# A change to a kernel

A Trainium2 kernel in raw Bass. Each change is traced through the code before it is run; then its result is given, and at the end why.

## The inputs

From the reference program:

~~~python
D_MODEL = 1024
BATCH = 1
SEQ = 256
DEPTH = 2
GRID_W = 64
CTX_LEN = 256
DIFF_HEADS = D_MODEL // 256
DIFF_QK_DIM = 64
DIFF_V_DIM = 2 * DIFF_QK_DIM
DIFF_WIDTH = DIFF_HEADS * DIFF_V_DIM
GLA_HEADS = D_MODEL // 256
GLA_DK = 64
GLA_DV = 128
GLA_WIDTH = GLA_HEADS * GLA_DV
GLA_GATE_RANK = 16
GLA_GATE_NORMALIZER = 16.0
GLA_CHUNK = 64
MIX_WIDTH = DIFF_WIDTH + GLA_WIDTH
Q_BLOCK = 128
ROPE_THETA = 10000.0
D_FF = 2816
N_EXPERTS = 8
TOP_K = 2
N_DENSE = (DEPTH + 1) // 2
N_MOE = DEPTH // 2
N_MOD = 6
EPS = 1e-6
IN_SIZES = (2 * DIFF_HEADS * DIFF_QK_DIM, 2 * DIFF_HEADS * DIFF_QK_DIM, DIFF_WIDTH, GLA_HEADS * GLA_DK, GLA_HEADS * GLA_DK, GLA_WIDTH, GLA_WIDTH, 2 * GLA_GATE_RANK)
IN_OFFSETS = tuple(int(o) for o in np.cumsum(IN_SIZES)[:-1])
N_IN = int(sum(IN_SIZES))
kernel_name = 'hybrid_diffattn_gla_moe_dit_block'
_drawn_inputs = setup_inputs
def setup_inputs(seed: int = 0) -> dict:
    key = jax.random.key(seed)
    ks = jax.random.split(key, 24)
    f32 = jnp.float32
    nrm = lambda k, shape, s: jax.random.normal(k, shape, f32) * s
    gain = lambda k, shape: 1.0 + 0.02 * jax.random.normal(k, shape, f32)
    return {
        'x': nrm(ks[0], (BATCH, SEQ, D_MODEL), 1.0),
        'c': nrm(ks[1], (BATCH, D_MODEL), 1.0),
        'ctx': nrm(ks[2], (BATCH, CTX_LEN, D_MODEL), 1.0),
        'c_ctx': nrm(ks[3], (D_MODEL,), 1.0),
        'w_mod': nrm(ks[4], (DEPTH, D_MODEL, N_MOD * D_MODEL), 0.5 * D_MODEL ** -0.5),
        'b_mod': nrm(ks[5], (DEPTH, N_MOD * D_MODEL), 0.02),
        'g_pre_mix': gain(ks[6], (DEPTH, D_MODEL)),
        'g_post_mix': gain(ks[7], (DEPTH, D_MODEL)),
        'g_pre_ffn': gain(ks[8], (DEPTH, D_MODEL)),
        'g_post_ffn': gain(ks[9], (DEPTH, D_MODEL)),
        'w_in': nrm(ks[10], (DEPTH, D_MODEL, N_IN), D_MODEL ** -0.5),
        'gla_gate_w2': nrm(ks[11], (DEPTH, 2, GLA_GATE_RANK, GLA_HEADS * GLA_DK), GLA_GATE_RANK ** -0.5),
        'gla_gate_b': nrm(ks[12], (DEPTH, 2, GLA_HEADS * GLA_DK), 0.1),
        'diff_lambda': nrm(ks[13], (DEPTH, 4, DIFF_QK_DIM), 0.1),
        'diff_subln': gain(ks[14], (DEPTH, DIFF_V_DIM)),
        'gla_onorm': gain(ks[15], (DEPTH, GLA_DV)),
        'w_out': nrm(ks[16], (DEPTH, MIX_WIDTH, D_MODEL), MIX_WIDTH ** -0.5),
        'ffn_w1': nrm(ks[17], (N_DENSE, D_MODEL, D_FF), D_MODEL ** -0.5),
        'ffn_w3': nrm(ks[18], (N_DENSE, D_MODEL, D_FF), D_MODEL ** -0.5),
        'ffn_w2': nrm(ks[19], (N_DENSE, D_FF, D_MODEL), D_FF ** -0.5),
        'router': nrm(ks[20], (N_MOE, D_MODEL, N_EXPERTS), D_MODEL ** -0.5),
        'moe_w1': nrm(ks[21], (N_MOE, N_EXPERTS, D_MODEL, D_FF), D_MODEL ** -0.5),
        'moe_w3': nrm(ks[22], (N_MOE, N_EXPERTS, D_MODEL, D_FF), D_MODEL ** -0.5),
        'moe_w2': nrm(ks[23], (N_MOE, N_EXPERTS, D_FF, D_MODEL), D_FF ** -0.5),
    }
def setup_inputs(seed=0):
    import zlib
    import numpy as np
    out = dict(_drawn_inputs(seed))
    spreads = {}
    factors = {'g_pre_mix': 3.208,
     'g_post_mix': 4.336,
     'g_post_ffn': 5.976,
     'diff_lambda': 2.978,
     'diff_subln': 4.358,
     'gla_onorm': 3.93}
    for name, (base, spread) in spreads.items():
        noise = np.random.default_rng([zlib.crc32(name.encode()), seed]).standard_normal(out[name].shape)
        drawn = base * np.exp(spread * noise) if base else spread * noise
        out[name] = __import__('jax').numpy.asarray(drawn.astype(out[name].dtype))
    for name, factor in factors.items():
        out[name] = (out[name] * factor).astype(out[name].dtype)
    return out
~~~

## The kernel

This version passes the check below. Parts that the changes do not touch are left out, as marked.

~~~python
from contextlib import ExitStack
import concourse.bass as bass
from concourse import mybir
F32 = mybir.dt.float32
F32R = mybir.dt.float32r
I32 = mybir.dt.int32
ACT = mybir.ActivationFunctionType
ALU = mybir.AluOpType
X_AXIS = mybir.AxisListType.X
P = 128
D_MODEL, CTX, LAT, DEPTH = 1024, 256, 256, 2
T = CTX + LAT
TILES = T // P
KT = D_MODEL // P
HEADS, QK, VD = 4, 64, 128
WIDTH = HEADS * VD
RANK = 16
CHUNK = 64
D_FF = 2816
FT = D_FF // P
EXPERTS = 8
N_MOD = 6
GRID_W = 64
ROPE_THETA = 10000.0
EPS = 1e-6
LAM_INIT = (0.2, 0.35550906759096937)
UNIT = 2048
RING = 3
MOD_A = 2 * D_MODEL // 256
MOD_UNITS = N_MOD * D_MODEL // 256
IN_F, IN_K = 6, 6
OUT_UNITS = D_MODEL // 256
UP_UNITS, DOWN_UNITS = FT, FT // 2
FC = D_FF // 256
EXPERT_UNITS = 3 * FC
# ... lines 36 to 51 left out
U, N_UNITS = unit_numbers()
C_IDENT, C_TRI, C_UPPER, C_ONES, C_PERM, C_IOTA = 0, 128, 384, 512, 640, 768
C_SELB, C_SELC, C_EPS, C_DESC, N_CONST = 1024, 1280, 1282, 1283, 1296
V_C, V_CC = 0, 8
V_LAYER, V_STRIDE = 16, 66
V_GPM, V_GPF, V_SUB, V_ON, V_BMOD = 0, 8, 16, 17, 18
N_COLS = V_LAYER + DEPTH * V_STRIDE + 4
def token_tiles(l, stage):
    return range(TILES) if l == 0 or stage == "mix" else range(CTX // P, TILES)
def mod_steps(part):
    units = range(MOD_A) if part == "a" else range(MOD_A, MOD_UNITS)
    for j in units:
        yield "mod", j
        if j > units[0]:
            yield "modx", j - 1
    yield "modx", units[-1]
def is_gate(j):
    return (j // 4) in (2, 5)
def chunk_order(d):
    n = CTX // CHUNK
    return list(range(2 * n)) if d == 0 else list(range(n))[::-1] + list(range(n, 2 * n))[::-1]
# ... lines 73 to 85 left out
STEPS = expert_steps()
def attn_items(l):
    return [(h, t) for t in token_tiles(l, "out") for h in range(HEADS)]
def gla_items(l):
    return [(h, t) for t in token_tiles(l, "out") for h in range(HEADS)]
def psum_jobs():
    out = []
    for l in range(DEPTH):
# ... lines 94 to 125 left out
        else:
            out += [("H2", q) for q in range(4)] + [("LG",), ("POS",)]
    return {key: n for n, key in enumerate(out)}
JOBS = psum_jobs()
BANKS = 8
BASE = 16512
A_RAW, A_HI, A_LO = 0, 6144, 12288
A_X = 18432
A_ACTT = 22528
A_GATE = 30720
A_V, A_GV, A_GG, A_GQ, A_GK = 34816, 36864, 38912, 40960, 41984
A_GL, A_GT, A_OD, A_GLRT = 43008, 45056, 47104, 49152
A_CONST = 49664
A_COLS = A_CONST + N_CONST
A_WSM = A_COLS + N_COLS
A_GW2 = A_WSM + 576
A_AM = A_GW2 + 512
A_STAT = A_AM + 512
A_ROUTE = A_OD + 1024
A_AT, A_ATS, A_SIL = A_V, 46080, 48128
def release_points():
    at = {}
    for l in range(DEPTH):
        for j in range(MOD_UNITS):
            at[(U["mod_a", l] + j) if j < MOD_A else (U["mod_b", l] + j - MOD_A)] = ("job", JOBS["mod", l, j])
        for u in range(IN_F):
            at[U["in", l] + u] = ("job", JOBS["F", l, 2 * u + 1])
        for u in range(IN_K):
            at[U["in", l] + IN_F + u] = ("job", JOBS["K", l, u, 1])
        for u in range(OUT_UNITS):
            at[U["out", l] + u] = ("job", JOBS["Y", l, u, 1 if l == 0 else 0])
    for j in range(UP_UNITS):
        at[U["up", 0] + j] = ("job", JOBS["GU", 0, j, 1])
    for i in range(DOWN_UNITS):
        at[U["down", 0] + i] = ("tile", 2 * i + 1) if i < DOWN_UNITS - 1 else ("job", JOBS["D", 0, TILES - 1, 1])
    return at
RELEASE = release_points()
PASSES = ((0, 0), (0, 1), (1, 0))
def n_keys(t):
    return CTX if t < CTX // P else T
TURN_BANK = 3
def up_bank(c, tau):
    return c % 2 if tau == 0 else 2
def build(nc, ctx, units, x_in, ctx_in, const_in, cols_in, wsm_in, gw2_in, lam_in, rope_in, aux_in, out):
    def at(name, offset, shape, dt=F32):
        size = 1
        for s in shape[1:]:
            size *= s
        return nc.alloc_sbuf_tensor_at(name, shape, dt, offset=BASE + 4 * offset)
    stat_at = [A_STAT]
    def stat(name, n, dt=F32):
        here = stat_at[0]
        stat_at[0] += -(-n // 8) * 8
        return at(name, here, [P, n], dt)
    raw = at("raw", A_RAW, [P, RING, UNIT])
    w_hi = at("w_hi", A_HI, [P, RING, UNIT], F32R)
    w_lo = at("w_lo", A_LO, [P, RING, UNIT], F32R)
    X = at("X", A_X, [P, TILES, D_MODEL])
    act_hi = at("act_hi", A_ACTT, [P, KT, T], F32R)
    act_lo = at("act_lo", A_ACTT + 4096, [P, KT, T], F32R)
# ... lines 186 to 202 left out
    GT = at("GT", A_GT, [P, 4, T])
# ... lines 204 to 215 left out
    c_cols = at("c_cols", A_GL + 3072, [P, KT, P], F32R)
    lam_in_sb = at("lam_in_sb", A_GL, [P, DEPTH, 2, 2, QK])
    lam_prod = at("lam_prod", A_GL + 512, [P, DEPTH, 2, QK])
    mod_row = at("mod_row", A_OD, [4, 2, 256])
    mod_row_b = at("mod_row_b", A_GQ, [4, 2, 256])
# ... lines 221 to 253 left out
    row_max, neg_max, row_sum, row_inv = (at(n, stat_at[0] + 8 * i, [P, 2, 2]) for i, n in
                                          enumerate(("row_max", "neg_max", "row_sum", "row_inv")))
# ... lines 256 to 261 left out
    psum = nc.alloc_psum_tensor("psum", [P, BANKS, 512], F32)
# ... lines 263 to 266 left out
    def sem(name):
        if name not in sems:
            sems[name] = nc.alloc_semaphore(name)
        return sems[name]
    loaded, x_loaded, rope_loaded, gw2_loaded, aux_loaded, stored = (
        sem(n) for n in ("loaded", "x_loaded", "rope_loaded", "gw2_loaded", "aux_loaded", "stored"))
    arrived = [sem(f"arrived{s}") for s in range(RING)]
    hi_ready, lo_ready, units_used = sem("hi_ready"), sem("lo_ready"), sem("units_used")
    filled = sem("filled")
    emptied = [sem(f"emptied{b}") for b in range(BANKS)]
    def bank(key):
        return psum[:, JOBS[key] % BANKS, :]
    def wait_filled(eng, key):
        eng.wait_ge(filled, JOBS[key] + 1)
    def wait_copied(eng, key):
        eng.wait_ge(emptied[JOBS[key] % BANKS], JOBS[key] // BANKS + 1)
    def wait_emptied(pe, key):
        if JOBS[key] >= BANKS:
            pe.wait_ge(emptied[JOBS[key] % BANKS], JOBS[key] // BANKS)
    def wait_released(eng, n):
        kind, count = RELEASE[n]
        eng.wait_ge(filled if kind == "job" else sem("down_tiles"), count + 1)
    def esem(name, tau):
        return sem(f"e_{name}{tau}")
    def wait_expert_unit_used(eng, e, m):
        before = m < 0
        m %= EXPERT_UNITS
        for c, here in enumerate(STEPS):
            for name, unit, chunk in (("half", here.get("up", (-1,))[0], c), ("up", here.get("up", (-1,))[-1], c),
                                      ("down", here.get("down", -1), c - 2)):
                if unit == m:
                    for tau in range(2):
                        eng.wait_ge(esem(name, tau), (e + (0 if before else 1)) * FC + (chunk + 1))
    def both(eng, many, work, signals):
        work(0)
        with eng.If(many):
            work(1)
            eng.nop()
        with eng.Else():
            for name, count in signals:
                eng.sem_inc(esem(name, 1), count)
    rt = stat("rt", 12)
    assert BASE + 4 * stat_at[0] <= nc.sbuf_usable_end, stat_at[0]
    weights, acts = (w_hi, w_lo), (act_hi, act_lo)
    y_mix_of, y_ffn_of, y_moe_of = (lambda t: y_mix[:, t, :]), (lambda t: y_ffn[:, t, :]), (lambda t: y_moe[:, t - 2, :])
    block = ctx.enter_context(nc.Block())
    @block.sync
    def _(sp):
        def load(slot, n):
            sp.dma_start(raw[:, slot, :], units[bass.ds(n, 1)].rearrange("a p n -> (a p) n")).then_inc(arrived[slot], 16)
        for n in range(RING):
            load(n, n)
        rounds = N_UNITS // RING
        with sp.Fori(1, rounds) as i:
            for s in range(RING):
                sp.wait_ge(lo_ready, i * RING + (s - RING + 1))
                load(s, i * RING + s)
        for n in range(rounds * RING, N_UNITS):
            sp.wait_ge(lo_ready, n - RING + 1)
            load(n % RING, n)
        sp.wait_ge(sem("x_ffn1"), 2)
# ... lines 328 to 335 left out
        for l in range(DEPTH):
            pool.wait_ge(sem("lam_ready") if l == 0 else sem("x_ffn0"), 1 if l == 0 else TILES)
            pool.memset(c_cols[:, :, :].bitcast(F32), 0.0).then_inc(sem("c_zero"), 1)
            pool.wait_ge(filled, JOBS["T", l, "mix", 0] + 1)
            pool.dma_start(rope[:, :, :], rope_in).then_inc(rope_loaded, 16)
            if l == 1:
                pool.wait_ge(filled, JOBS["Z", 0, TILES - 1] + 1)
            pool.dma_start(gw2[:, :], gw2_in[l]).then_inc(gw2_loaded, 16)
            pool.wait_ge(sem(f"gexp{l}"), 16)
            pool.memset(c_cols[:, :, :].bitcast(F32), 0.0).then_inc(sem("c_zero"), 1)
            pool.wait_ge(sem(f"merged{l}"), 2)
            pool.dma_start(aux[:, :, :], aux_in[l]).then_inc(aux_loaded, 16)
    @block.scalar
    def _(act):
        split = [0]
        def split_upto(n):
            while split[0] <= min(n, U["moe", 1] - 1):
                i = split[0]
                act.wait_ge(arrived[i % RING], 16 * (i // RING + 1))
                if i >= RING:
                    wait_released(act, i - RING)
                act.activation(w_hi[:, i % RING, :], raw[:, i % RING, :], ACT.Copy).then_inc(hi_ready, 1)
                split[0] += 1
        def copy_out(key, dst, src, scale=1.0):
            wait_filled(act, key)
            act.activation(dst, src, ACT.Copy, scale=scale).then_inc(emptied[JOBS[key] % BANKS], 1)
        for dst, src in ((const, const_in), (cols, cols_in), (wsm, wsm_in)):
            act.dma_start(dst[:, :], src).then_inc(loaded, 16)
        act.dma_start(lam_in_sb[:, :, :, :, :].rearrange("p a b c d -> p (a b c d)"),
                      lam_in.to_broadcast([P, DEPTH * 4 * QK])).then_inc(loaded, 16)
        for i, src in enumerate((ctx_in, x_in)):
            act.dma_start(X[:, 2 * i:2 * i + 2, :],
                          src.rearrange("(t p) d -> p t d", p=P)).then_inc(x_loaded, 16)
        act.wait_ge(loaded, 64)
        act.activation(c_act[:, :], cols[:, 0:16], ACT.Silu).then_inc(sem("c_act"), 1)
        act.wait_ge(sem("lam_sum"), 1)
        act.activation(lam_exp[:, :], lam_sum[:, :], ACT.Exp).then_inc(sem("lam_exp"), 1)
        def modulation(l, part):
            u0 = U[f"mod_{part}", l] - (0 if part == "a" else MOD_A)
            n = 2 * l + (part == "b")
            act.wait_ge(sem("c_act"), 1)
            act.wait_ge(sem("c_zero"), n + 1)
            for i in range(2):
                act.activation(c_cols[:, :, 2 * i], c_act[:, 8 * i:8 * i + 8], ACT.Copy).then_inc(sem("c_hi"), 1)
            row = mod_row if part == "a" else mod_row_b
            for kind, j in mod_steps(part):
                if kind == "mod":
                    split_upto(u0 + j + 2)
                    if not is_gate(j):
                        if j - 2 >= (0 if part == "a" else MOD_A):
                            wait_filled(act, ("modx", l, j - 2))
                        copy_out(("mod", l, j), row[:, j % 2, :], bank(("mod", l, j))[0:4, 0:256])
# ... lines 388 to 391 left out
        def mean_square(name, l, stage, tiles, src, junk, wait):
            done = sem(f"{name}_{stage}{l}")
            for n, t in enumerate(tiles):
                wait(n)
                if n:
                    act.wait_ge(done, n)
                act.activation(junk(t), src(t), ACT.Square, accum_out=ssq[:, t:t + 1]).then_inc(done, 1)
            act.wait_ge(done, len(tiles))
            act.activation(std[:, tiles[0]:TILES], ssq[:, tiles[0]:TILES], ACT.Sqrt, bias=eps,
                           scale=1.0 / D_MODEL).then_inc(done, 1)
        def norm(l, stage):
            tiles = token_tiles(l, stage)
            source, count = {("mix", 0): (x_loaded, 32), ("mix", 1): (sem("x_ffn0"), TILES),
                             ("ffn", 0): (sem("x_mix0"), TILES), ("ffn", 1): (sem("x_mix1"), 2)}[stage, l]
            mean_square("norm", l, stage, tiles, lambda t: X[:, t, :], lambda t: xn[:, t, :],
                        lambda n: act.wait_ge(source, count))
        def halves(l, stage):
            return (0, 1) if l == 0 or stage == "mix" else (1,)
        def modulated(l, stage):
            w = 0 if stage == "mix" else 1
            act.wait_ge(sem(f"scale{l}"), 4 * (w + 1))
            for k in range(KT):
# ... lines 414 to 423 left out
                if len(sides) == 2:
                    wait_copied(act, key)
                    act.activation(act_hi[:, k, :], hf[:, k % RING, :], ACT.Copy).then_inc(sem(f"act_hi_{stage}{l}"), 1)
        def in_projection(l):
            act.activation(glr_hi[:, :, :], wsm[:, l * 256:(l + 1) * 256].rearrange("p (k n) -> p k n", n=32),
                           ACT.Copy).then_inc(sem(f"glr_hi{l}"), 1)
            for u in range(IN_F):
                split_upto(U["in", l] + u + 2)
                for f in (2 * u, 2 * u + 1):
                    dst = (qT[:, f, :] if f < 4 else kT[:, f - 4, :] if f < 8 else
                           gqT[:, f - 8, :] if f < 10 else gkT[:, f - 10, :])
                    copy_out(("F", l, f), dst, bank(("F", l, f)), QK ** -0.5 if f in (8, 9) else 1.0)
            for u in range(IN_K):
                split_upto(U["in", l] + IN_F + u + 2)
# ... lines 438 to 442 left out
        def attention(l):
            items = attn_items(l)
            n = len(items)
            for i in range(n + 2):
                if i < n:
                    b, keys = i % 2, n_keys(items[i][1])
                    act.wait_ge(sem(f"neg_max{l}"), i + 1)
                    if i >= 2:
                        wait_filled(act, ("PT", l, i - 2))
# ... lines 452 to 470 left out
        def head_std(l, dst, src, last):
            t0 = 4 * token_tiles(l, "out")[0]
            wait_copied(act, last)
            act.activation(dst[:, t0:16], src[:, t0:16], ACT.Sqrt, bias=eps, scale=1.0 / VD).then_inc(sem(f"head_std{l}"), 1)
# ... lines 475 to 510 left out
        def merged(l):
            lo = token_tiles(l, "out")[0] * P
            for f in range(KT):
                key = ("MT", l, f)
                wait_filled(act, key)
                if f >= RING:
                    act.wait_ge(sem(f"act_lo_out{l}"), f - RING + 1)
                gain = sub_gain[:, l:l + 1] if f < 4 else cols[:, V_LAYER + l * V_STRIDE + V_ON:][:, 0:1]
                act.activation(hf[:, f % RING, lo:T], bank(key)[:, lo:T], ACT.Copy, scale=gain).then_inc(
                    emptied[JOBS[key] % BANKS], 1)
                wait_copied(act, key)
                act.activation(act_hi[:, f, lo:T], hf[:, f % RING, lo:T], ACT.Copy).then_inc(sem(f"act_hi_out{l}"), 1)
        def out_projection(l):
            for u in range(OUT_UNITS):
                split_upto(U["out", l] + u + 2)
                for g in range(2 if l == 0 else 1):
                    key, t = ("Y", l, u, g), 2 * g if l == 0 else 2
                    copy_out(key, y_mix[:, t:t + 2, u * 256:(u + 1) * 256], bank(key).rearrange("p (t n) -> p t n", t=2))
            act.wait_ge(sem(f"act_lo_out{l}"), KT)
            mean_square("post", l, "mix", token_tiles(l, "out"), y_mix_of, lambda t: y_junk[:, :],
                        lambda n: wait_copied(act, key))
        def dense_ffn():
# ... lines 533 to 539 left out
            for f in range(FT):
# ... lines 541 to 543 left out
                if f >= 2:
                    act.wait_ge(sem("down_tiles"), f - 1)
                act.activation(ffn_hi[:, f % 2, :], ffnT[:, f, :], ACT.Copy).then_inc(sem("ffn_hi"), 1)
            for t in range(TILES):
                for h in range(2):
# ... lines 549 to 563 left out
            out_projection(l)
            norm(l, "ffn")
            modulated(l, "ffn")
            if l == 0:
                dense_ffn()
        for q in range(4):
            key = ("H2", q)
            wait_filled(act, key)
            act.activation(h2_hi[:, q // 2, (q % 2) * 512:(q % 2 + 1) * 512], bank(key), ACT.Copy).then_inc(sem("h2_hi"), 1)
        act.wait_ge(sem("top_gap"), 1)
        act.activation(rt[:, 4:6], rt[:, 4:6], ACT.Exp).then_inc(sem("top_exp"), 1)
        wait_copied(act, ("POS",))
        with act.Fori(0, EXPERTS) as e:
            many = act.value_load(counts_i[0:1, bass.ds(e, 1)], min_val=0, max_val=LAT) > P
            split_m = [0]
            def split_expert(m_max):
                while split_m[0] <= min(m_max, EXPERT_UNITS - 1):
                    m = split_m[0]
                    n = U["moe", 1] + m
                    act.wait_ge(arrived[n % RING], e * (16 * EXPERT_UNITS // RING) + 16 * (n // RING + 1))
                    wait_expert_unit_used(act, e, m - RING)
                    act.activation(w_hi[:, n % RING, :], raw[:, n % RING, :], ACT.Copy).then_inc(hi_ready, 1)
                    split_m[0] += 1
            def gathered(tau):
                for b in range(2):
                    act.wait_ge(esem("gather", tau), e * 4 + (b + 1))
                    act.activation(xt_hi[:, 4 * b:4 * b + 4, tau, :], psum[:, 4 + b, :].rearrange("p (k n) -> p k n", n=P),
                                   ACT.Copy).then_inc(esem("xt_hi", tau), 1)
            def silu(c, tau):
                act.wait_ge(esem("up", tau), (e + 1) * FC + (c + 1))
                if c:
                    act.wait_ge(esem("act", tau), e * FC + c)
                act.activation(e_sil[:, tau, :], psum[:, up_bank(c, tau), 0:256], ACT.Silu).then_inc(esem("sil", tau), 1)
            def turned(c, tau):
                act.wait_ge(esem("turn", tau), e * FC + (c + 1))
                if c >= 2:
                    act.wait_ge(esem("down", tau), (e + 1) * FC + (c - 1))
                act.activation(eT_hi[:, tau, c % 2, :], psum[:, TURN_BANK, 0:256], ACT.Copy).then_inc(esem("eT_hi", tau), 1)
            def scattered(tau):
                act.wait_ge(esem("selT", tau), e + 1)
                act.activation(selT[:, :, :], psum[:, TURN_BANK, 0:256].rearrange("p (t n) -> p t n", t=2),
                               ACT.Copy).then_inc(esem("selT_copy", tau), 1)
                act.wait_ge(esem("down", tau), (e + 2) * FC)
                if tau:
                    act.wait_ge(esem("scatter", 0), (e + 1) * 4)
                for h in range(2):
                    act.activation(ey_hi[:, h * 512:(h + 1) * 512], psum[:, 4 + 2 * tau + h, :], ACT.Copy).then_inc(
                        esem("ey_hi", tau), 1)
            split_expert(2)
            both(act, many, gathered, [("xt_hi", 2)])
            for c in range(FC + 2):
                here = STEPS[c]
                if "up" in here:
                    split_expert(here["up"][1] + 2)
                    both(act, many, lambda tau: silu(c, tau), [("sil", 1)])
                else:
                    split_expert(EXPERT_UNITS - 1)
                if 1 <= c <= FC:
                    both(act, many, lambda tau: turned(c - 1, tau), [("eT_hi", 1)])
            both(act, many, scattered, [("selT_copy", 1), ("ey_hi", 2)])
        for tau in range(2):
            act.wait_ge(esem("added", tau), EXPERTS * 4 + 1)
        mean_square("post", 1, "ffn", (2, 3), y_moe_of, lambda t: y_junk[:, :], lambda n: None)
    @block.vector
    def _(dve):
        steps = [0]
        def link(ins):
            steps[0] += 1
            ins.then_inc(sem("dve_step"), 1)
            dve.wait_ge(sem("dve_step"), steps[0])
        split = [0]
        def split_upto(n):
            while split[0] <= min(n, U["moe", 1] - 1):
                i = split[0]
                dve.wait_ge(hi_ready, i + 1)
                dve.tensor_tensor(w_lo[:, i % RING, :], raw[:, i % RING, :], w_hi[:, i % RING, :].bitcast(F32),
                                  ALU.subtract).then_inc(lo_ready, 1)
                split[0] += 1
        def empties(ins, key):
            ins.then_inc(emptied[JOBS[key] % BANKS], 1)
        dve.wait_ge(loaded, 64)
        link(dve.tensor_tensor(lam_prod[:, :, :, :], lam_in_sb[:, :, :, 0, :], lam_in_sb[:, :, :, 1, :], ALU.mult))
        dve.tensor_reduce(lam_sum[:, :], lam_prod[:, :, :, :].rearrange("p a b d -> p (a b) d"), X_AXIS,
                          ALU.add).then_inc(sem("lam_sum"), 1)
        dve.wait_ge(sem("lam_exp"), 1)
        for l in range(DEPTH):
            dve.scalar_tensor_tensor(neg_lam[:, l:l + 1], lam_exp[:, 2 * l + 1:2 * l + 2], LAM_INIT[l],
                                     lam_exp[:, 2 * l:2 * l + 1], ALU.subtract, ALU.subtract)
            ins = dve.tensor_scalar(sub_gain[:, l:l + 1], cols[:, V_LAYER + l * V_STRIDE + V_SUB:][:, 0:1],
                                    1.0 - LAM_INIT[l], None, ALU.mult)
        ins.then_inc(sem("lam_ready"), 1)
        def modulation(l, part):
            u0 = U[f"mod_{part}", l] - (0 if part == "a" else MOD_A)
            n = 2 * l + (part == "b")
            dve.wait_ge(sem("c_hi"), 2 * n + 2)
            for i in range(2):
                dve.tensor_tensor(c_cols[:, :, 2 * i + 1], c_act[:, 8 * i:8 * i + 8],
                                  c_cols[:, :, 2 * i].bitcast(F32), ALU.subtract).then_inc(sem("c_lo"), 1)
            for kind, j in mod_steps(part):
                key = (kind, l, j)
                c0 = (j % 4) * 256
                if kind == "mod":
                    split_upto(u0 + j + 2)
                    if is_gate(j):
# ... lines 668 to 676 left out
                        dve.tensor_tensor(mod_row_b[:, j % 2, :], mod_row_b[:, j % 2, :], aux[:, 1, c0:c0 + 256],
                                          ALU.mult).then_inc(sem(f"gate_row{l}"), 1)
                elif not is_gate(j):
                    w, s, k = (0 if j < 12 else 1), (j // 4) % 3, 2 * (j % 4)
# ... lines 681 to 686 left out
                    if s == 1:
                        gain = cols[:, base + (V_GPM if w == 0 else V_GPF) + k:][:, 0:2].unsqueeze(2).to_broadcast([P, 2, 2])
                        wait_copied(dve, key)
                        dve.scalar_tensor_tensor(dst, dst, 1.0, gain, ALU.add, ALU.mult).then_inc(sem(f"scale{l}"), 1)
        def norm(l, stage):
            tiles = token_tiles(l, stage)
            dve.wait_ge(sem(f"norm_{stage}{l}"), len(tiles) + 1)
            link(dve.reciprocal(rstd[:, tiles[0]:TILES], std[:, tiles[0]:TILES]))
            for t in tiles:
                dve.tensor_scalar(xn[:, t, :], X[:, t, :], rstd[:, t:t + 1], None, ALU.mult).then_inc(
                    sem(f"xn_{stage}{l}"), 1)
        def low_parts(l, stage, lo):
            for k in range(KT):
                dve.wait_ge(sem(f"act_hi_{stage}{l}"), k + 1)
                dve.tensor_tensor(act_lo[:, k, lo:T], hf[:, k % RING, lo:T], act_hi[:, k, lo:T].bitcast(F32),
                                  ALU.subtract).then_inc(sem(f"act_lo_{stage}{l}"), 1)
        def in_projection(l):
            dve.wait_ge(sem(f"glr_hi{l}"), 1)
            dve.tensor_tensor(glr_lo[:, :, :], wsm[:, l * 256:(l + 1) * 256].rearrange("p (k n) -> p k n", n=32),
                              glr_hi[:, :, :].bitcast(F32), ALU.subtract).then_inc(sem(f"glr_lo{l}"), 1)
            split_upto(U["mod_b", l] - 1)
            key = ("glrT", l)
            wait_filled(dve, key)
            empties(dve.tensor_copy(glrT[0:32, :], bank(key)[0:32, :]), key)
        def rotate(l):
            cos, sin = (rope[:, i:i + 1, :].to_broadcast([P, 2, LAT]) for i in range(2))
            dve.wait_ge(rope_loaded, 16 * (l + 1))
            for b in range(4):
                key = ("rope", l, b)
                dst = (qT if b < 2 else kT)[:, 2 * (b % 2):2 * (b % 2) + 2, CTX:T]
                wait_filled(dve, key)
                empties(dve.tensor_tensor(rope_tmp[:, :, :], bank(key).rearrange("p (h n) -> p h n", h=2), sin,
                                          ALU.mult), key)
                link(dve.tensor_tensor(dst, dst, cos, ALU.mult))
                wait_copied(dve, key)
                dve.tensor_tensor(dst, dst, rope_tmp[:, :, :], ALU.add).then_inc(sem(f"roped{l}"), 1)
                dve.wait_ge(sem(f"roped{l}"), b + 1)
        def attention(l):
            items = attn_items(l)
            n = len(items)
            for i in range(n + 1):
                if i < n:
                    b, keys = i % 2, n_keys(items[i][1])
                    for j in range(2):
                        wait_filled(dve, ("S", l, i, j))
                        ins = dve.tensor_reduce(row_max[:, b, j:j + 1], bank(("S", l, i, j))[:, 0:keys], X_AXIS, ALU.max)
                    link(ins)
                    dve.tensor_scalar(neg_max[:, b, :], row_max[:, b, :], -QK ** -0.5, None, ALU.mult).then_inc(
                        sem(f"neg_max{l}"), 1)
                if i >= 1:
                    b, keys = (i - 1) % 2, n_keys(items[i - 1][1])
                    for j in range(2):
                        wait_copied(dve, ("S", l, i - 1, j))
                    link(dve.reciprocal(row_inv[:, b, :], row_sum[:, b, :]))
                    link(dve.tensor_scalar(row_inv[:, b, 1:2], row_inv[:, b, 1:2], neg_lam[:, l:l + 1], None, ALU.mult))
                    link(dve.tensor_scalar(probs[:, b, 1, 0:keys], probs[:, b, 1, 0:keys], row_inv[:, b, 1:2], None,
                                           ALU.mult))
                    dve.scalar_tensor_tensor(probs[:, b, 0, 0:keys], probs[:, b, 0, 0:keys], row_inv[:, b, 0:1],
                                             probs[:, b, 1, 0:keys], ALU.mult, ALU.add).then_inc(sem(f"probs{l}"), 1)
            heads_normed(l, od, od_std, od_rstd, 1)
        def heads_normed(l, dst, s, r, count):
            t0 = token_tiles(l, "out")[0]
            dve.wait_ge(sem(f"head_std{l}"), count)
            link(dve.reciprocal(r[:, 4 * t0:16], s[:, 4 * t0:16]))
            part = dst[:, t0:TILES, :].rearrange("p t (h n) -> p (t h) n", n=P)
            dve.tensor_tensor(part, part, r[:, 4 * t0:16].unsqueeze(2).to_broadcast([P, 16 - 4 * t0, P]),
                              ALU.mult).then_inc(sem(f"merged{l}"), 1)
        def gla(l):
            wait_copied(dve, ("O", l, len(attn_items(l)) - 1))
            for t in range(TILES):
                key = ("Z", l, t)
                dve.wait_ge(sem(f"zabs{l}"), t + 1)
                empties(dve.tensor_scalar(gl[:, t, :], bank(key), 0.0, None, ALU.min), key)
            for t in range(TILES):
                wait_copied(dve, ("Z", l, t))
                dve.wait_ge(sem(f"gate_log{l}"), TILES + t + 1)
                dve.tensor_tensor(gl[:, t, :], gl[:, t, :], zabs[:, t, :], ALU.subtract).then_inc(sem(f"gl{l}"), 1)
            last_of, mid_of = (CHUNK - 1, 0), (CHUNK // 2 - 1, CHUNK // 2)
            view = lambda a: a.rearrange("p (c n) -> p c n", n=CHUNK)
            for dp in range(4):
                d = dp // 2
                wait_copied(dve, ("G", l, dp))
                g = view(GT[:, dp, :])
                at_chunk = lambda i: g[:, :, i:i + 1].to_broadcast([P, T // CHUNK, CHUNK])
                dve.tensor_tensor(view(gexp[:, 0, dp, :]), g, at_chunk(mid_of[d]), ALU.subtract).then_inc(sem(f"gsub{l}"), 1)
                dve.tensor_tensor(view(gexp[:, 2, dp, :]), at_chunk(last_of[d]), g, ALU.subtract).then_inc(sem(f"gsub{l}"), 1)
            for dp in range(4):
                d, pair = divmod(dp, 2)
                dve.wait_ge(sem(f"gexp{l}"), 4 * dp + 4)
                link(dve.tensor_copy(decay[:, dp, :], view(gexp[:, 3, dp, :])[:, :, last_of[d]]))
                for kind, other in ((2, gkT), (0, gqT), (1, gkT), (3, gqT)):
                    dve.tensor_tensor(gexp[:, kind, dp, :], gexp[:, kind, dp, :], other[:, pair, :],
                                      ALU.mult).then_inc(sem(f"gmul{l}"), 1)
            for dp in range(4):
                order = chunk_order(dp // 2)
                for n in range(7):
# ... lines 783 to 789 left out
                    else:
                        ins = dve.scalar_tensor_tensor(states[:, dp, after, :], states[:, dp, here, :],
                                                       decay[:, dp, here:here + 1], ds, ALU.mult, ALU.add)
                    if n in (5, 6):
                        empties(ins, key)
                        wait_copied(dve, key)
                    else:
                        link(ins)
            for i, (h, t) in enumerate(gla_items(l)):
                key = ("M", l, i)
                wait_filled(dve, key)
# ... lines 801 to 810 left out
            wait_copied(dve, ("OG", l, len(gla_items(l)) - 1))
            link(dve.tensor_tensor(og[:, t0:TILES, :], og[:, t0:TILES, :], gg[:, t0:TILES, :], ALU.mult))
            heads_normed(l, og, og_std, og_rstd, 2)
        def residual(l, stage, y):
            tiles = token_tiles(l, "out")
            dve.wait_ge(sem(f"post_{stage}{l}"), len(tiles) + 1)
            link(dve.reciprocal(rstd[:, tiles[0]:TILES], std[:, tiles[0]:TILES]))
            w = 0 if stage == "mix" else 1
            for j in range(8, 12) if w == 0 else range(20, 24):
                wait_copied(dve, ("modx", l, j))
            for t in tiles:
                link(dve.scalar_tensor_tensor(y(t), y(t), rstd[:, t:t + 1],
                                              gate[:, w, 0 if t < 2 else 1, :], ALU.mult, ALU.mult))
                dve.tensor_tensor(X[:, t, :], X[:, t, :], y(t), ALU.add).then_inc(sem(f"x_{stage}{l}"), 1)
        def dense_ffn():
            for j in range(UP_UNITS):
                split_upto(U["up", 0] + j + 2)
                wait_copied(dve, ("GU", 0, j, 0))
                key = ("GU", 0, j, 1)
                wait_filled(dve, key)
                empties(dve.tensor_tensor(ffnT[:, j, :], ffn_sil[:, j % 2, :], bank(key), ALU.mult), key)
            for f in range(FT):
                split_upto(U["down", 0] + f // 2 + 1)
                dve.wait_ge(sem("ffn_hi"), f + 1)
                dve.tensor_tensor(ffn_lo[:, f % 2, :], ffnT[:, f, :], ffn_hi[:, f % 2, :].bitcast(F32),
                                  ALU.subtract).then_inc(sem("ffn_lo"), 1)
        for l in range(DEPTH):
            split_upto(U["mod_a", l] + 2)
# ... lines 839 to 855 left out
        for q in range(4):
            key = ("H2", q)
            part = slice((q % 2) * 512, (q % 2 + 1) * 512)
            dve.wait_ge(sem("h2_hi"), q + 1)
            empties(dve.tensor_tensor(h2_lo[:, q // 2, part], bank(key), h2_hi[:, q // 2, part].bitcast(F32),
                                      ALU.subtract), key)
        link(dve.memset(y_moe[:, :, :], 0.0))
        field = lambda i: route[:, :, i, :]
        two = lambda i: rt[:, 2 * i:2 * i + 2]
        wide = lambda a: a.unsqueeze(2).to_broadcast([P, 2, EXPERTS])
        LOGIT, FIRST, SECOND, TAKEN, POSITION, WEIGHT = range(6)
# ... lines 867 to 870 left out
        wait_copied(dve, key)
        for n, pick in enumerate((FIRST, SECOND)):
            link(dve.tensor_reduce(two(n), field(LOGIT), X_AXIS, ALU.max))
            link(dve.tensor_tensor(field(pick), field(LOGIT), wide(two(n)), ALU.is_equal))
            link(dve.tensor_tensor(field(pick), field(pick), descending, ALU.mult))
            link(dve.tensor_reduce(two(3), field(pick), X_AXIS, ALU.max))
            link(dve.tensor_tensor(field(pick), field(pick), wide(two(3)), ALU.is_equal))
            if n == 0:
                link(dve.scalar_tensor_tensor(field(LOGIT), field(FIRST), -3.0e38, field(LOGIT), ALU.mult, ALU.add))
        dve.tensor_tensor(two(2), two(1), two(0), ALU.subtract).then_inc(sem("top_gap"), 1)
        dve.tensor_tensor(field(TAKEN), field(FIRST), field(SECOND), ALU.add).then_inc(sem("taken"), 1)
        dve.wait_ge(sem("top_exp"), 1)
        link(dve.tensor_scalar(two(4), two(2), 1.0, None, ALU.add))
        link(dve.reciprocal(two(4), two(4)))
        link(dve.tensor_tensor(two(5), two(4), two(2), ALU.mult))
        link(dve.tensor_tensor(field(FIRST), field(FIRST), wide(two(4)), ALU.mult))
        link(dve.tensor_tensor(field(SECOND), field(SECOND), wide(two(5)), ALU.mult))
        link(dve.tensor_tensor(field(WEIGHT), field(FIRST), field(SECOND), ALU.add))
        key = ("POS",)
        wait_filled(dve, key)
        dve.tensor_copy(field(POSITION), bank(key)[:, 0:2 * EXPERTS].rearrange("p (t e) -> p t e", t=2))
        empties(dve.tensor_copy(counts_i[:, :], bank(key)[:, 2 * EXPERTS:3 * EXPERTS]), key)
        wait_copied(dve, key)
        for tau in range(2):
            dve.sem_inc(esem("added", tau), 1)
        with dve.Fori(0, EXPERTS) as e:
            many = dve.value_load(counts_i[0:1, bass.ds(e, 1)], min_val=0, max_val=LAT) > P
            split_m = [0]
            def split_expert(m_max):
                while split_m[0] <= min(m_max, EXPERT_UNITS - 1):
                    n = U["moe", 1] + split_m[0]
                    dve.wait_ge(hi_ready, e * EXPERT_UNITS + (n + 1))
                    dve.tensor_tensor(w_lo[:, n % RING, :], raw[:, n % RING, :], w_hi[:, n % RING, :].bitcast(F32),
                                      ALU.subtract).then_inc(lo_ready, 1)
                    split_m[0] += 1
            def gathered(tau):
                for b in range(2):
                    dve.wait_ge(esem("gather", tau), e * 4 + (b + 3))
                    dve.tensor_copy(xt_lo[:, 4 * b:4 * b + 4, tau, :],
                                    psum[:, 6 + b, :].rearrange("p (k n) -> p k n", n=P)).then_inc(esem("xt_lo", tau), 1)
            def product(c, tau):
                dve.wait_ge(esem("sil", tau), e * FC + (c + 1))
                if c >= 2:
                    dve.wait_ge(esem("turn", tau), e * FC + (c - 1))
                dve.tensor_tensor(e_act[:, tau, c % 2, :], e_sil[:, tau, :], psum[:, up_bank(c, tau), 256:512],
                                  ALU.mult).then_inc(esem("act", tau), 1)
            def turned(c, tau):
                dve.wait_ge(esem("eT_hi", tau), e * FC + (c + 1))
                dve.tensor_tensor(eT_lo[:, tau, c % 2, :], psum[:, TURN_BANK, 0:256],
                                  eT_hi[:, tau, c % 2, :].bitcast(F32), ALU.subtract).then_inc(esem("eT_lo", tau), 1)
            def scattered(tau):
                for h in range(2):
                    dve.wait_ge(esem("ey_hi", tau), e * 2 + (h + 1))
                    part = slice(h * 512, (h + 1) * 512)
                    dve.tensor_tensor(ey_lo[:, part], psum[:, 4 + 2 * tau + h, :], ey_hi[:, part].bitcast(F32),
                                      ALU.subtract).then_inc(esem("ey_lo", tau), 1)
                for n in range(4):
                    tt, part = n // 2, slice((n % 2) * 512, (n % 2 + 1) * 512)
                    dve.wait_ge(esem("scatter", tau), e * 4 + (n + 1))
                    if tau:
                        dve.wait_ge(esem("added", 0), e * 4 + (n + 2))
                    dve.scalar_tensor_tensor(y_moe[:, tt, part], psum[:, n % 2, :], e_cols[:, 3 * tt + 2:3 * tt + 3],
                                             y_moe[:, tt, part], ALU.mult, ALU.add).then_inc(esem("added", tau), 1)
            for tau in range(2):
                dve.wait_ge(esem("added", tau), e * 4 + 1)
# ... lines 936 to 938 left out
            for tt in range(2):
                dve.tensor_scalar(sel[:, tt, :], const[:, C_IOTA:C_IOTA + 2 * P], e_cols[:, 3 * tt + 1:3 * tt + 2],
                                  e_cols[:, 3 * tt:3 * tt + 1], ALU.is_equal, ALU.mult).then_inc(sem("sel"), 1)
            split_expert(2)
            both(dve, many, gathered, [("xt_lo", 2)])
            for c in range(FC + 2):
# ... lines 945 to 948 left out
                else:
                    split_expert(EXPERT_UNITS - 1)
                if 1 <= c <= FC:
                    both(dve, many, lambda tau: turned(c - 1, tau), [("eT_lo", 1)])
# ... lines 953 to 957 left out
    def _(pe):
        pe.wait_ge(loaded, 64)
        def three(dst, lhs, rhs, first, last):
            for n, (a, b) in enumerate(PASSES):
                ins = pe.matmul(dst, lhs(a), rhs(b), start=first and n == 0, stop=last and n == 2)
            return ins
        def unit(n):
            pe.wait_ge(lo_ready, n + 1)
            return n % RING
        def modulation(l, part):
            u0 = U[f"mod_{part}", l] - (0 if part == "a" else MOD_A)
            row = mod_row if part == "a" else mod_row_b
            pe.wait_ge(sem("c_lo"), 2 * (2 * l + (part == "b")) + 2)
            gates = 0
            for kind, j in mod_steps(part):
                key = (kind, l, j)
                if kind == "mod":
# ... lines 975 to 994 left out
        def turn(l, stage):
            tiles = token_tiles(l, stage)
            pe.wait_ge(sem(f"xn_{stage}{l}"), len(tiles))
            for k in range(KT):
                key = ("T", l, stage, k)
                wait_emptied(pe, key)
                for t in tiles:
                    ins = pe.transpose(bank(key)[:, t * P:(t + 1) * P], xn[:, t, k * P:(k + 1) * P], ident)
                ins.then_inc(filled, 1)
# ... lines 1004 to 1039 left out
        def rotate(l):
            for b in range(4):
                key = ("rope", l, b)
                src = qT if b < 2 else kT
                wait_emptied(pe, key)
                for i in range(2):
                    h = 2 * (b % 2) + i
                    wait_copied(pe, ("F", l, h + (0 if b < 2 else 4)))
                    ins = pe.matmul(bank(key)[:, i * 256:(i + 1) * 256], const[:, C_PERM:C_PERM + P], src[:, h, CTX:T],
                                    start=True, stop=True)
                ins.then_inc(filled, 1)
# ... lines 1051 to 1083 left out
        def gla(l):
# ... lines 1085 to 1123 left out
            for i in range(len(items) + 1):
# ... lines 1125 to 1134 left out
                if i >= 1:
# ... lines 1136 to 1139 left out
                    if i == 1:
                        for dp in range(4):
                            for half in range(2):
                                wait_copied(pe, ("DS", l, dp, half))
                    wait_emptied(pe, key)
                    for d in range(2):
# ... lines 1146 to 1244 left out
        with pe.Fori(0, EXPERTS) as e:
            many = pe.value_load(counts_i[0:1, bass.ds(e, 1)], min_val=0, max_val=LAT) > P
            def eunit(m):
                n = U["moe", 1] + m
                pe.wait_ge(lo_ready, e * EXPERT_UNITS + (n + 1))
                return n % RING
            def gather(tau):
                if tau:
                    pe.wait_ge(esem("xt_hi", 0), e * 2 + 2)
                    pe.wait_ge(esem("xt_lo", 0), e * 2 + 2)
                for n in range(4):
                    src = (h2_hi, h2_lo)[n // 2]
                    for k in range(4):
                        kk = 4 * (n % 2) + k
                        for tt in range(2):
                            ins = pe.matmul(psum[:, 4 + n, k * P:(k + 1) * P], src[:, tt, kk * P:(kk + 1) * P],
                                            sel[:, tt, tau * P:(tau + 1) * P], start=tt == 0, stop=tt == 1)
                    ins.then_inc(esem("gather", tau), 1)
            def up(c, half, s, tau):
                if half == 0:
                    if c == 0:
# ... lines 1266 to 1274 left out
                for kk in range(4):
                    k = 4 * half + kk
                    ins = three(psum[:, up_bank(c, tau), :], lambda a: (xt_hi, xt_lo)[a][:, k, tau, :],
                                lambda b: weights[b][:, s, kk * 512:(kk + 1) * 512], k == 0, k == KT - 1)
                ins.then_inc(esem(("half", "up")[half], tau), 1)
            def turned(c, tau):
                pe.wait_ge(esem("act", tau), e * FC + (c + 1))
                if tau:
                    pe.wait_ge(esem("eT_lo", 0), e * FC + (c + 1))
                elif c:
                    for i in range(2):
                        pe.wait_ge(esem("eT_lo", i), e * FC + c)
                for j in range(2):
                    ins = pe.transpose(psum[:, TURN_BANK, j * P:(j + 1) * P], e_act[:, tau, c % 2, j * P:(j + 1) * P], ident)
                ins.then_inc(esem("turn", tau), 1)
            def down(c, s, tau):
                pe.wait_ge(esem("eT_lo", tau), e * FC + (c + 1))
                for j in range(2):
                    for h in range(2):
                        ins = three(psum[:, 4 + 2 * tau + h, :],
                                    lambda a: (eT_hi, eT_lo)[a][:, tau, c % 2, j * P:(j + 1) * P],
                                    lambda b: weights[b][:, s, j * D_MODEL + h * 512:j * D_MODEL + (h + 1) * 512],
                                    c == 0 and j == 0, c == FC - 1 and j == 1)
                ins.then_inc(esem("down", tau), 1)
# ... lines 1299 to 1354 left out
def rope_constants():
    import numpy as np
    n_freq = QK // 4
    inv = (np.float32(ROPE_THETA) ** (-np.arange(n_freq, dtype=np.float32) / np.float32(n_freq))).astype(np.float32)
    token, feature = np.arange(LAT), np.arange(P)
    place = np.where((feature[:, None] % QK) < QK // 2, token // GRID_W, token % GRID_W).astype(np.float32)
    angle = place * inv[feature % n_freq][:, None]
    sign = np.where(feature % 32 < 16, -1.0, 1.0).astype(np.float32)[:, None]
    return np.ascontiguousarray(np.stack([np.cos(angle), np.sin(angle) * sign], 1).astype(np.float32))
# ... lines 1364 to 1366 left out
    def by_rows(w):
        return w.reshape(KT, P, 256).transpose(1, 0, 2).reshape(P, UNIT)
    units = np.empty((N_UNITS, P, UNIT), np.float32)
    n = 0
    def put(w):
        nonlocal n
        units[n] = w
        n += 1
# ... lines 1375 to 1427 left out
def kernel(**inputs):
    import concourse.bacc as bacc
    from concourse.bass_utils import run_bass_kernel_spmd as run
    arrays = pack(inputs)
    nc = bacc.Bacc("TRN2", target_bir_lowering=False, num_devices=1)
    args = {k: nc.dram_tensor(k, x.shape, F32, kind="ExternalInput").ap() for k, x in arrays.items()}
    out = nc.dram_tensor("out", (1, LAT, D_MODEL), F32, kind="ExternalOutput").ap()
    with ExitStack() as ctx:
        build(nc, ctx, *(args[k] for k in ("units", "x_in", "ctx_in", "const_in", "cols_in", "wsm_in", "gw2_in",
                                           "lam_in", "rope_in", "aux_in")), out)
    return run(nc, [arrays], core_ids=[0]).results[0]["out"]
~~~

## The check

Each version is built for the chip and then run in the instruction-level simulator with its race detector on. The run must end, and the outputs must be finite and agree with the reference within bounds. A version can fail by a data race, a semaphore race, a deadlock, NaN or inf, wrong values, a read of memory that it has not written, or a refusal by the build. The simulator fills memory that was never written with NaN and refuses most reads of bytes that still belong to an earlier tile.

## Change 1, to the kernel above

~~~diff
--- before.py
+++ after.py
@@ -161,6 +161,7 @@
     return at
 RELEASE = release_points()
 PASSES = ((0, 0), (0, 1), (1, 0))
+HALVES = (slice(0, UNIT // 2), slice(UNIT // 2, UNIT))
 def n_keys(t):
     return CTX if t < CTX // P else T
 TURN_BANK = 3
@@ -354,7 +355,8 @@
                 act.wait_ge(arrived[i % RING], 16 * (i // RING + 1))
                 if i >= RING:
                     wait_released(act, i - RING)
-                act.activation(w_hi[:, i % RING, :], raw[:, i % RING, :], ACT.Copy).then_inc(hi_ready, 1)
+                for part in HALVES:
+                    act.activation(w_hi[:, i % RING, part], raw[:, i % RING, part], ACT.Copy).then_inc(hi_ready, 1)
                 split[0] += 1
         def copy_out(key, dst, src, scale=1.0):
             wait_filled(act, key)
@@ -582,7 +584,8 @@
                     n = U["moe", 1] + m
                     act.wait_ge(arrived[n % RING], e * (16 * EXPERT_UNITS // RING) + 16 * (n // RING + 1))
                     wait_expert_unit_used(act, e, m - RING)
-                    act.activation(w_hi[:, n % RING, :], raw[:, n % RING, :], ACT.Copy).then_inc(hi_ready, 1)
+                    for part in HALVES:
+                        act.activation(w_hi[:, n % RING, part], raw[:, n % RING, part], ACT.Copy).then_inc(hi_ready, 1)
                     split_m[0] += 1
             def gathered(tau):
                 for b in range(2):
@@ -635,9 +638,11 @@
         def split_upto(n):
             while split[0] <= min(n, U["moe", 1] - 1):
                 i = split[0]
-                dve.wait_ge(hi_ready, i + 1)
-                dve.tensor_tensor(w_lo[:, i % RING, :], raw[:, i % RING, :], w_hi[:, i % RING, :].bitcast(F32),
-                                  ALU.subtract).then_inc(lo_ready, 1)
+                for half, part in enumerate(HALVES):
+                    dve.wait_ge(hi_ready, 2 * i + half + 1)
+                    ins = dve.tensor_tensor(w_lo[:, i % RING, part], raw[:, i % RING, part],
+                                            w_hi[:, i % RING, part].bitcast(F32), ALU.subtract)
+                ins.then_inc(lo_ready, 1)
                 split[0] += 1
         def empties(ins, key):
             ins.then_inc(emptied[JOBS[key] % BANKS], 1)
@@ -725,14 +730,6 @@
             items = attn_items(l)
             n = len(items)
             for i in range(n + 1):
-                if i < n:
-                    b, keys = i % 2, n_keys(items[i][1])
-                    for j in range(2):
-                        wait_filled(dve, ("S", l, i, j))
-                        ins = dve.tensor_reduce(row_max[:, b, j:j + 1], bank(("S", l, i, j))[:, 0:keys], X_AXIS, ALU.max)
-                    link(ins)
-                    dve.tensor_scalar(neg_max[:, b, :], row_max[:, b, :], -QK ** -0.5, None, ALU.mult).then_inc(
-                        sem(f"neg_max{l}"), 1)
                 if i >= 1:
                     b, keys = (i - 1) % 2, n_keys(items[i - 1][1])
                     for j in range(2):
@@ -743,6 +740,14 @@
                                            ALU.mult))
                     dve.scalar_tensor_tensor(probs[:, b, 0, 0:keys], probs[:, b, 0, 0:keys], row_inv[:, b, 0:1],
                                              probs[:, b, 1, 0:keys], ALU.mult, ALU.add).then_inc(sem(f"probs{l}"), 1)
+                if i < n:
+                    b, keys = i % 2, n_keys(items[i][1])
+                    for j in range(2):
+                        wait_filled(dve, ("S", l, i, j))
+                        ins = dve.tensor_reduce(row_max[:, b, j:j + 1], bank(("S", l, i, j))[:, 0:keys], X_AXIS, ALU.max)
+                    link(ins)
+                    dve.tensor_scalar(neg_max[:, b, :], row_max[:, b, :], -QK ** -0.5, None, ALU.mult).then_inc(
+                        sem(f"neg_max{l}"), 1)
             heads_normed(l, od, od_std, od_rstd, 1)
         def heads_normed(l, dst, s, r, count):
             t0 = token_tiles(l, "out")[0]
@@ -899,9 +904,11 @@
             def split_expert(m_max):
                 while split_m[0] <= min(m_max, EXPERT_UNITS - 1):
                     n = U["moe", 1] + split_m[0]
-                    dve.wait_ge(hi_ready, e * EXPERT_UNITS + (n + 1))
-                    dve.tensor_tensor(w_lo[:, n % RING, :], raw[:, n % RING, :], w_hi[:, n % RING, :].bitcast(F32),
-                                      ALU.subtract).then_inc(lo_ready, 1)
+                    for i, part in enumerate(HALVES):
+                        dve.wait_ge(hi_ready, e * (2 * EXPERT_UNITS) + (2 * n + i + 1))
+                        ins = dve.tensor_tensor(w_lo[:, n % RING, part], raw[:, n % RING, part],
+                                                w_hi[:, n % RING, part].bitcast(F32), ALU.subtract)
+                    ins.then_inc(lo_ready, 1)
                     split_m[0] += 1
             def gathered(tau):
                 for b in range(2):
~~~

### Trace

1. Hunks in order.
- Hunk 1: new module name `HALVES`, two slices, 0:1024 and 1024:2048.
- Hunk 2: ACT `split_upto` writes `w_hi` in two activations, each adding 1 to `hi_ready`.
- Hunk 3: ACT `split_expert` gets the same split inside the expert loop.
- Hunk 4: DVE `split_upto` waits on `hi_ready` at `2 * i + half + 1`, writes `w_lo` in two subtracts, and adds one `lo_ready` on the last.
- Hunks 5 and 6: DVE `attention` moves the row-max block (`row_max`, `neg_max`, banks of `S`) below the probabilities block of item i-1.
- Hunk 7: DVE `split_expert` waits at `e * (2 * EXPERT_UNITS) + (2 * n + i + 1)`, with two subtracts and one `lo_ready`.

2. Names and shapes. `HALVES` is defined at module level before `build`. UNIT is 2048, so each half is 1024 fp32 and together they cover [P, 2048]. `raw`, `w_hi` and `w_lo` are SBUF tensors; ACT and DVE may read and write SBUF, and every operand starts at a multiple of 4 bytes. In DVE `split_upto` the inner variables are `half` and `part`, so `i` stays the unit number. In `split_expert` the inner `i` is local and the unit is `n`. No shadowing occurs, and no space is added.

3. Counts of `hi_ready` before the experts. ACT adds 2 per unit. Unit 0: ACT brings it to 1 and then 2; DVE waits for 1, then 2. Unit 3 (slot 0): ACT gives 7 and 8; DVE waits for 2*3+1 = 7, then 8. Unit 50 (slot 2): waits for 101 and 102, after 100 from units 0 to 49. All increments come from ACT in its queue order, and ScalarE's queue is strict FIFO, so no other printed increment can meet a wait.

4. Counts in the experts. The unit numbers come from a left-out function, but the lists give mod 2*24 = 48, in 2*12 = 24, out 2*4 = 8, up 22 and down 11. That makes 113 before the last group if the experts come last, which is how the old formula treats them. With n = 113 + m:
- e = 0, m = 0: DVE waits for 227 and 228. ACT stands at 226 after 113 units and adds 1, then 1.
- e = 3, m = 16: base 198, n = 129, waits for 198+259 = 457 and 458. ACT has given 2*(113+99+16) = 456 before that unit.
- e = 7, m = 32: base 462, n = 145, waits for 753 and 754. The total is 2*(113+264) = 754.

Both engines reach `split_expert(EXPERT_UNITS - 1)` in every pass, so 66 increments occur per expert. The counts agree exactly.

5. Does a single `lo_ready` per unit keep its readers right? SP waits `lo_ready` at `i * RING + (s - RING + 1)`, and PE at `n + 1` or `e * EXPERT_UNITS + (n + 1)`. All count one per unit, and DVE still gives one. The `ins.then_inc(lo_ready, 1)` stands after the inner loop, so it is on the second half. Is the first half complete then? VectorE is a strict FIFO whose next operation does not start until the pipe empties, per the Trainium skill's VectorE page on the DRAIN. That page warns that a dependent same-engine read needs a semaphore, because a reader can see the last columns stale. Here the second subtract reads nothing the first wrote, and PE reads only after the second, 1024-column subtract has completed. The row-max pair has the same form: `link(ins)` stands on its second reduce and covers both. This closes on the engine's order.

6. Could SP overwrite `raw` while a half is being read? Loading unit 3 into slot 0 waits for `lo_ready` 1. That follows the second DVE subtract, which waited for `hi_ready` 2, so both ACT reads of `raw` are complete. The first DVE read precedes the second in the FIFO. The reload is ordered after all four reads.

7. Could ACT overwrite `w_hi` early? Before unit i both halves stand behind `wait_released(act, i - RING)`, which sits outside the inner loop and so covers both activations. The released job is a PE result needing `lo_ready` of that unit, hence both DVE reads of the old `w_hi`. In the experts `wait_expert_unit_used` stands in the same place. On the DVE side the first-half write of `w_lo` waits for the first-half `hi_ready`, which follows ACT's release wait, so PE has finished with the old `w_lo`. The half granularity opens no window.

8. Attention, new DVE order, by hand.
- i = 0: only the row-max block; filled S(0,0) and S(0,1), reduces into `row_max[:, 0]`, link, `neg_max` 1.
- i = 1: `wait_copied` S(0,j), the probability chain on b = 0, `probs` 1; then the reduces of item 1 and `neg_max` 2.
- i = 7: probabilities of item 6 (b = 0), then the row max of item 7 (b = 1), `neg_max` 8.
- i = n (16 in layer 0, 8 in layer 1): only the probabilities of item n-1.

The `neg_max` and `probs` totals are still n each. The waits that move are the `wait_filled` on S(i) and the link after the reduces; none is lost.

9. Can this deadlock? The new edge is `neg_max` of item i after the copy of S(i-1). ACT emits the work of item i-1 behind `act.wait_ge(sem(f"neg_max{l}"), i + 1)`, which for that trip asks for count i, already given by DVE's trip i-1. ACT also waits for PT(i-3), which needs `probs` of item i-3, given by DVE two trips earlier. The ACT lines after that wait and PE's attention loop are left out. The printed `if i < n` branch, with its neg-max wait and the PT(i-2) guard for the same `b`, places the exponential of item i in trip i. Nothing printed makes the copy of S(i-1) need `neg_max` count i+1. PE's S(i) may have been issued already or come later; DVE's probabilities of i-1 no longer need it. No cycle forms on the printed lines.

10. Did any engine lean on the old order, where `probs` of i-1 implied the reduces of S(i) were done? PE refills an S bank after `emptied`, which ACT raises after its `neg_max` wait, and that wait follows both reduces. PSUM reads by ACT and DVE of one S bank stay separated by the same semaphore, so there is no bank collision there.

11. Small buffers. `neg_max[:, b]` for item i overwrites what ACT read for item i-2; DVE waited for the copy of S(i-2) in trip i-1. `row_sum[:, b]` is rewritten by ACT at item i after PT(i-2) filled, which follows `probs` of i-2 and so the reciprocal's read. The new order only makes that read earlier. `row_max[:, b]` and `row_inv[:, b]` are DVE-only, with linked operations between uses. The reduce now beside the final `scalar_tensor_tensor` shares no bytes with it: one uses `probs` and `row_inv`, the other PSUM and `row_max`.

12. `emptied` waits. In trip i, DVE's wait for S(i-1,j) is at `JOBS // BANKS + 1`. Later jobs in that bank cannot start until this one is emptied, through `wait_emptied`, so another job's increment cannot satisfy the wait first. Moving it relative to the S(i) wait leaves that intact.

13. Weighing. The riskiest new access is PE's read of the first half of `w_lo`, signalled only by the second subtract; DVE's FIFO order with `ins.then_inc(lo_ready, 1)` on the later instruction closes it. The next risk is the attention reorder against unseen ACT and PE lines, where the printed neg-max wait of trip i-1 is already met. No fault was found, and the version is expected to pass.

Verdict before the run: it passes the check (chance of passing: 93 in 100).

### Result

The version passed the check.

## Why change 1 passed

A near version deadlocked:

~~~text
DeadlockException: Deadlock detected!
simulate(): machine quiescent with 11 timeline(s) still parked — deadlock:
  Core 0: PE waits for DVE, DVE waits for PE.
  The program has branches, so an instruction said to be still to come may never run.
  Core 0: PE is stuck at I-5187 (EventSemaphore, just before kernel.py:969): lo_ready (Sem110) is 11 and must be >= 12. DVE I-2545 (TensorTensor, kernel.py:643) would add 1, but comes 2 instructions after I-2541, where DVE is stuck; 122 more instructions would add to it.
[cut]
~~~

From that version to this one:

~~~diff
--- before.py
+++ after.py
@@ -639,6 +639,6 @@
             while split[0] <= min(n, U["moe", 1] - 1):
                 i = split[0]
-                for n, part in enumerate(HALVES):
-                    dve.wait_ge(hi_ready, 2 * i + n + 1)
+                for half, part in enumerate(HALVES):
+                    dve.wait_ge(hi_ready, 2 * i + half + 1)
                     ins = dve.tensor_tensor(w_lo[:, i % RING, part], raw[:, i % RING, part],
                                             w_hi[:, i % RING, part].bitcast(F32), ALU.subtract)
~~~

The place most easily broken is DVE `split_upto(n)`. Its new inner loop sits inside `while split[0] <= min(n, ...)`, which rereads the parameter `n` on every pass. The line `for half, part in enumerate(HALVES):` leaves `n` alone, so each call still splits every unit up to its target.

The near version wrote `for n, part in enumerate(HALVES):`. After one unit, `n` is 1. The first call, `split_upto(U["mod_a", l] + 2)`, then stops after two units instead of three, and every later call adds at most one. The eight `mod_a` steps bring the total to 10, and `split_upto(U["mod_b", l] - 1)` in `in_projection` adds one. That gives the message's "lo_ready (Sem110) is 11 and must be >= 12". PE needs unit 11, while DVE has moved on to a later wait on PE, so the two wait on each other. Which wait holds DVE at I-2541 is in the cut part.

The rule comes from Python scoping in the code: a loop variable rebinds the bound. In `split_expert` the bound is `m_max` and the inner name is `i`, so `n` survives. The counts match too: two `hi_ready` per unit, waits at `2 * i + half + 1`, and one `lo_ready`.

The trace in hindsight. The forecast was right. Step 2 decided it: "the inner variables are `half` and `part`", "No shadowing occurs". It did not say that a reused `n` would cut the while bound short. The counts of steps 3 and 4 recompute: 113 units, 457 and 458, 753 and 754.

Step 5 is false where it says VectorE's "next operation does not start until the pipe empties": the Trainium skill's VectorE page adds that an operation that is not held starts earlier. Early signalling on a chip is not run.

Steps 9 and 10 rest partly on left-out attention lines, as in "`emptied`, which ACT raises after its `neg_max` wait". The pass settles for the simulator that the reorder neither deadlocks nor races.

To carry over. When a single instruction inside a progress loop becomes a small inner loop, check that the new loop variable does not reuse the name that the outer `while` bound or the unit index reads, then recount each semaphore per unit.
